# A change to a kernel

A Trainium2 kernel in Tile. Each change is traced through the code before it is run; then its result is given, and at the end why.

## The inputs

From the reference program:

~~~python
D_MODEL = 1024
BATCH = 1
SEQ = 2048
DEPTH = 1
CHUNK = 64
A_LEFT_CHUNKS = 8
A_BAND = (A_LEFT_CHUNKS + 1) * CHUNK
HEAD_DIM = 64
MIX_WIDTH = D_MODEL
A_HEADS = 8
A_WIDTH = A_HEADS * HEAD_DIM
B_HEADS = 4
B_WIDTH = B_HEADS * 2 * HEAD_DIM
A_MAX_REL = 128
A_REL_SIZE = 2 * A_MAX_REL + 1
T5_BUCKETS = 32
T5_MAX_DIST = 128
D_FF = 2816
CONV_WIDTH = 3
Q_BLOCK = 128
RMS_EPS = 1e-6
IN_COLS = 3 * A_WIDTH + 3 * B_WIDTH
kernel_name = "hybrid_chunked_diff_convffn_trunk"
_drawn_inputs = setup_inputs
def setup_inputs(seed: int = 0) -> dict:
    key = jax.random.key(seed)
    ks = jax.random.split(key, 20)
    f32 = jnp.float32
    nrm = lambda k, shape, scale: (jax.random.normal(k, shape, f32) * scale)
    return {
        "x": nrm(ks[0], (BATCH, SEQ, D_MODEL), 1.0),
        "attn_norm_g": 1.0 + nrm(ks[1], (DEPTH, D_MODEL), 0.02),
        "w_in": nrm(ks[2], (DEPTH, D_MODEL, IN_COLS), D_MODEL ** -0.5),
        "a_rel_bias": nrm(ks[3], (DEPTH, A_HEADS, A_REL_SIZE), 0.2),
        "t5_bias": nrm(ks[4], (T5_BUCKETS, 2 * B_HEADS), 0.2),
        "lambda_q1": nrm(ks[5], (DEPTH, HEAD_DIM), 0.1),
        "lambda_k1": nrm(ks[6], (DEPTH, HEAD_DIM), 0.1),
        "lambda_q2": nrm(ks[7], (DEPTH, HEAD_DIM), 0.1),
        "lambda_k2": nrm(ks[8], (DEPTH, HEAD_DIM), 0.1),
        "subln_g": 1.0 + nrm(ks[9], (DEPTH, 2 * HEAD_DIM), 0.02),
        "w_out": nrm(ks[10], (DEPTH, MIX_WIDTH, D_MODEL), MIX_WIDTH ** -0.5),
        "ffn_norm_g": 1.0 + nrm(ks[11], (DEPTH, D_MODEL), 0.02),
        "w_up": nrm(ks[12], (DEPTH, D_MODEL, 2 * D_FF), D_MODEL ** -0.5),
        "conv_w": nrm(ks[13], (DEPTH, CONV_WIDTH, 2 * D_FF), CONV_WIDTH ** -0.5),
        "conv_b": nrm(ks[14], (DEPTH, 2 * D_FF), 0.02),
        "w_down": nrm(ks[15], (DEPTH, D_FF, D_MODEL), D_FF ** -0.5),
        "final_norm_g": 1.0 + nrm(ks[16], (D_MODEL,), 0.02),
    }
def setup_inputs(seed=0):
    import zlib
    import numpy as np
    out = dict(_drawn_inputs(seed))
    spreads = {}
    factors = {'a_rel_bias': 6.279,
     'lambda_q1': 8.0,
     'lambda_k2': 2.745,
     'subln_g': 4.618,
     'ffn_norm_g': 4.076,
     'conv_b': 4.297,
     'final_norm_g': 2.86}
    for name, (base, spread) in spreads.items():
        noise = np.random.default_rng([zlib.crc32(name.encode()), seed]).standard_normal(out[name].shape)
        drawn = base * np.exp(spread * noise) if base else spread * noise
        out[name] = __import__('jax').numpy.asarray(drawn.astype(out[name].dtype))
    for name, factor in factors.items():
        out[name] = (out[name] * factor).astype(out[name].dtype)
    return out
~~~

## The kernel

This version passes the check below. Parts that the changes do not touch are left out, as marked.

~~~python
from contextlib import ExitStack
import concourse.bass as bass
import concourse.tile as tile
from concourse import bass_isa, mybir
from concourse.masks import make_identity
from concourse._compat import with_exitstack
F16 = mybir.dt.float16
F32 = mybir.dt.float32
I32 = mybir.dt.int32
BF16 = mybir.dt.bfloat16
AF = mybir.ActivationFunctionType
ALU = mybir.AluOpType
AX = mybir.AxisListType
PSUM = bass.MemoryType.PSUM
DRAM = bass.MemoryType.DRAM
P = 128
S = 2048
D = 1024
NC = D // P
NT = S // P
TG = 512
NG = S // TG
DFF = 2816
NB = DFF // P
# ... lines 25 to 27 left out
PROF = 383
# ... lines 29 to 38 left out
MB = 3
# ... lines 40 to 55 left out
NK = NB // 2
# ... lines 57 to 77 left out
):
    nc = tc.nc
    V, A = nc.vector, nc.scalar
    const = ctx.enter_context(tc.tile_pool(name="const", bufs=1))
    tiny = ctx.enter_context(tc.tile_pool(name="tiny", bufs=3))
    dram = ctx.enter_context(tc.tile_pool(name="dram", bufs=1, space=DRAM))
    hpool = ctx.enter_context(tc.tile_pool(name="hpool", bufs=4))
    fac = const.tile([P, NC], F32, name="fac")
    nc.gpsimd.memset(fac, 0.0)
# ... lines 87 to 92 stand in the diff
    def rsqrt(dst, ss, n, scale, eps, mul):
        w = tiny.tile([P, 4], F32, name="rs_v", bufs=4)[:, :n]
        y = tiny.tile([P, 4], F32, name="rs_y", bufs=4)[:, :n]
        a = tiny.tile([P, 4], F32, name="rs_a", bufs=4)[:, :n]
        k = 0.5 / (mul * mul)
        V.tensor_scalar(w, ss, scale * k, eps * k, ALU.mult, ALU.add)
        V.tensor_scalar(y.bitcast(I32), w.bitcast(I32), 1, None, ALU.logical_shift_right)
        V.tensor_scalar(y.bitcast(I32), y.bitcast(I32), -1.0, float(0x5F3759DF - 2 ** 22 - 2 ** 31), ALU.mult, ALU.add)
        for it in range(3):
            if n == 1:
                V.scalar_tensor_tensor(a, y, w, y, ALU.mult, ALU.mult)
            else:
                V.tensor_tensor(a, y, y, ALU.mult)
                V.tensor_tensor(a, a, w, ALU.mult)
            V.scalar_tensor_tensor(dst if it == 2 else y, a, 1.5, y, ALU.subtract, ALU.mult)
# ... lines 108 to 130 stand in the diff
        ss = tiny.tile([P, 1], F32, name="ss")
        A.activation(junk, src, AF.Square, accum_out=ss)
# ... lines 133 to 138 stand in the diff
    cb = const.tile([P, 2 * NB], F32, name="cb")
# ... lines 140 to 145 stand in the diff
    nlam = const.tile([P, 1], F32, name="nlam")
    lnk = const.tile([P, 1], F32, name="lnk")
    hT = []
    repf = rep.rearrange("h a b -> h (a b)")
    with ExitStack() as at:
        kv = at.enter_context(tc.tile_pool(name="kv", bufs=8))
        sb = at.enter_context(tc.tile_pool(name="sb", bufs=2))
        wpool = at.enter_context(tc.tile_pool(name="wpool", bufs=1))
        gran = at.enter_context(tc.tile_pool(name="gran", bufs=8))
        ps_mm = at.enter_context(tc.tile_pool(name="ps_mm", bufs=MB, space=PSUM))
# ... lines 156 to 161 stand in the diff
        def granule(name, n=1024, dt=F32):
            shape = [P, n] if dt == F32 else [P, 2, n]
            return gran.tile(shape, dt, name=name, tag="S", bufs=8)
        def to_h(xt, h, t):
            r = tiny.tile([P, 1], F32, name="tn_r")
            hl = granule("hl", D, F16)
# ... lines 168 to 176 left out
        def make_h(tg, xts=None):
            h = hpool.tile([P, 2, NC, TG], F16, name="h")
            hT.append(h)
            for t in range(4):
# ... lines 181 to 187 left out
                if XP(tg, t):
                    nc.gpsimd.tensor_tensor(xs, xt, r.to_broadcast([P, D]), ALU.mult)
                else:
                    A.activation(xs, xt, AF.Copy, scale=r)
                for half in range(2):
                    T = ps_s.tile([P, 4, P], F32, name="T", tag="s")
                    for j in range(4):
                        c = half * 4 + j
                        nc.tensor.transpose(T[:, j], xs[:, c * P:(c + 1) * P], ident)
                    cs = slice(half * 4, half * 4 + 4)
# ... lines 198 to 203 stand in the diff
            nc.scalar.dma_start(cb, conv_b)
            for c in range(4, 8):
                V.tensor_copy(fac[:, c:c + 1], sub)
            lv = sb.tile([P, 4, 64], F32, name="lv", tag="osb", bufs=2)
            nc.scalar.dma_start(lv, lams.rearrange("o (a b) -> o a b", a=4).to_broadcast([P, 4, 64]))
            lj = sb.tile([P, 64], F32, name="lj", tag="osb", bufs=2)
            e = tiny.tile([P, 2], F32, name="e", tag="nb")
            for i in range(2):
                V.tensor_tensor(lj, lv[:, 2 * i], lv[:, 2 * i + 1], ALU.mult)
                V.tensor_reduce(e[:, i:i + 1], lj, AX.X, ALU.add)
            A.activation(e, e, AF.Exp)
            lam = tiny.tile([P, 1], F32, name="lam", tag="sc", bufs=3)
            V.tensor_tensor(lam, e[:, 0:1], e[:, 1:2], ALU.subtract)
            V.tensor_scalar(lam, lam, 0.8 - 0.6, None, ALU.add)
            V.tensor_scalar(nlam, lam, -1.0, None, ALU.mult)
            E = tiny.tile([P, 1], F32, name="lamE", tag="nsc", bufs=3)
            V.tensor_tensor(E, nlam, lam, ALU.max)
# ... lines 221 to 240 stand in the diff
            nc.sync.dma_start(raw, w_in[:, base + 512 * j: base + 512 * j + P].rearrange("(c p) n -> p c n", p=P))
# ... lines 242 to 249 stand in the diff
                A.activation(hl[:, 0], raw, AF.Copy)
                V.tensor_tensor(hl[:, 1], raw, hl[:, 0], ALU.subtract)
            else:
                nc.gpsimd.tensor_tensor(raw, raw, gs.unsqueeze(2).to_broadcast([P, NC, P]), ALU.mult)
                A.activation(hl[:, 0], raw, AF.Copy)
                nc.gpsimd.tensor_tensor(hl[:, 1], raw, hl[:, 0], ALU.subtract)
            w["hl"][j], w["E"][j] = hl, (E, RE)
        def load_bias(w, p):
            (Eq, REq), (Ek, REk), (Ev, _) = (w["E"][j] for j in range(3))
            sc = tiny.tile([P, 1], F32, name="sc", bufs=3)
            V.tensor_scalar(sc, Eq, Ek, 2.0 ** -11, ALU.mult, ALU.mult)
            nsc = tiny.tile([P, 1], F32, name="nsc", bufs=3)
            V.tensor_scalar(nsc, sc, -1.0, None, ALU.mult)
            isc = tiny.tile([P, 1], F32, name="isc", bufs=3)
            V.tensor_scalar(isc, REq, REk, 2.0 ** 11, ALU.mult, ALU.mult)
            w["sc"], w["nsc"] = sc, nsc
            near = kv.tile([P, 2, 256], F32, name="near", bufs=2)
            h0 = 2 * p
            nc.sync.dma_start(
                near, repf[h0:h0 + 2, 127:127 + P * (PROF - 1)]
                .rearrange("h (p m) -> p h m", m=PROF - 1)[:, :, 0:256])
            A.activation(near, near, AF.Copy, scale=isc)
            if p < 4:
                V.tensor_scalar(fac[:, p:p + 1], Ev, 2.0 ** -4, None, ALU.mult)
                far = kv.tile([P, 2, 384], F32, name="far", bufs=1)
                V.tensor_copy(far, near[:, :, 0:1].to_broadcast([P, 2, 384]))
# ... lines 276 to 283 left out
        def project(w, tg, j):
            hl, h = w["hl"][j], hT[tg]
            ps = ps_mm.tile([P, TG], F32, name="mm")
            n = 0
            for c in range(NC):
                for a, b in TERMS:
                    nc.tensor.matmul(ps, lhsT=hl[:, a, c, :], rhs=h[:, b, c, :], start=n == 0, stop=n == 3 * NC - 1)
                    n += 1
            return ps
        def proj_k(w, tg):
            ks = kv.tile([P, 2, TG], F16, name="ks")
# ... lines 295 to 299 left out
        def proj_v(w, tg):
            vs = kv.tile([P, 2, 4, P], F16, name="vs")
            hl, h = w["hl"][2], hT[tg]
            ps = ps_mm.tile([P, 4, P], F32, name="mm")
            for t in range(4):
                n = 0
                for c in range(NC):
                    for a, b in TERMS:
                        nc.tensor.matmul(ps[:, t], lhsT=h[:, a, c, t * P:(t + 1) * P], rhs=hl[:, b, c, :],
                                         start=n == 0, stop=n == 3 * NC - 1)
# ... lines 310 to 397 left out
        def attn_b(p, w, qs, groups, tg):
            osb = sb.tile([P, 4, P], F32, name="osb", bufs=2)
            ssq = tiny.tile([P, 4], F32, name="ssq")
            for t in range(4):
# ... lines 402 to 409 left out
                for f, (a, b) in enumerate(reversed(pieces(0, W, (F,)))):
                    ps = [ps_s.tile([P, 512], F32, name="s") for hd in range(2)]
                    scores([p_[:, :b - a] for p_ in ps], qs, t, groups, a, b)
                    for hd in range(2):
                        if a >= F:
                            bias = w["near"][:, hd, 256 - (W - a):256 - (W - b)]
                        else:
                            bias = w["near"][:, hd, 0:1].to_broadcast([P, b - a])
                        g, a0 = a // 1024, a % 1024
                        V.tensor_tensor_reduce(Sm[hd][g][:, a0:a0 + b - a], ps[hd][:, :b - a], bias, 1.0, m[hd],
                                               ALU.add, ALU.max, mx[:, hd, f:f + 1])
                        m[hd] = mx[:, hd, f:f + 1]
                for hd in range(2):
                    V.tensor_scalar(nb[:, hd:hd + 1], m[hd], w["nsc"], lnk, ALU.mult, ALU.add)
                    for g in range(len(gr)):
                        A.activation(Sm[hd][g], Sm[hd][g], AF.Exp, bias=nb[:, hd:hd + 1], scale=w["sc"],
                                     accum_out=l[:, hd, g:g + 1])
                    if len(gr) == 2:
                        V.tensor_tensor(l[:, hd, 0:1], l[:, hd, 0:1], l[:, hd, 1:2], ALU.add)
                rl = tiny.tile([P, 2], F32, name="rl")
                V.reciprocal(rl, l[:, :, 0])
# ... lines 431 to 433 left out
                for g, (a, b) in enumerate(gr):
                    n = b - a
                    if BP(i, g):
                        A.activation(Sm[1][g], Sm[1][g], AF.Copy, scale=ratio)
                        nc.gpsimd.tensor_tensor(Sm[0][g], Sm[0][g], Sm[1][g], ALU.add)
                    else:
                        V.scalar_tensor_tensor(Sm[0][g], Sm[1][g], ratio, Sm[0][g], ALU.mult, ALU.add)
                    hl = sb.tile([P, 2, n], F16, name="phl", tag="HL", bufs=2)
                    A.activation(hl[:, 0], Sm[0][g], AF.Copy)
                    nc.gpsimd.tensor_tensor(hl[:, 1], Sm[0][g], hl[:, 0], ALU.subtract)
                    pt = sb.tile([P, 2, n // P, P], F16, name="pt", tag="PT", bufs=3)
                    nc.sync.dma_start_transpose(pt.rearrange("p a b q -> p (a b) q"),
                                                hl.rearrange("p a w -> p (a w)"))
                    for j in range(n // P):
                        kt = a // P + j
                        vs = groups[kt // 4][1]
                        for k_, (a_, c_) in enumerate(TERMS):
# ... lines 451 to 453 left out
                A.activation(o, osb[:, t], AF.Square, accum_out=ssq[:, t:t + 1])
                if t == 3:
                    r = tiny.tile([P, 4], F32, name="rb")
                    rsqrt(r, ssq, 4, 1.0 / P, EPS, 2.0 ** 11)
                    V.tensor_tensor(osb, osb, r.unsqueeze(2).to_broadcast([P, 4, P]), ALU.mult)
                    store_oT(p, tg, osb)
                yield
        wam = const.tile([P, NC], F32, name="wam")
        wo, oinv = [], []
        def scan_wo():
# ... lines 464 to 472 stand in the diff
            for c in range(NC):
                if c % 4 == 0:
                    hl = hpool.tile([P, 2, 4, D], F16, name="wohl", tag="h")
                raw = wpool.tile([P, D], F32, name="woraw", tag="wraw", bufs=2)
                nc.sync.dma_start(raw, w_out[c * P:(c + 1) * P, :])
                split(hl[:, 0, c % 4], hl[:, 1, c % 4], raw, gs[:, c:c + 1])
                wo.append(hl[:, :, c % 4])
        def out_proj(pc):
            for t in range(4):
                ss = tiny.tile([P, 2], F32, name="ss2")
                xs = []
                for sd in range(2):
                    i = (2 * pc + sd) * 4 + t
                    oT = wpool.tile([P, 2, NC - 1, P], F16, name="oT", tag="whl", bufs=4)
                    nc.sync.dma_start(oT, oTd[i])
                    lhs = [oT[:, :, c] for c in range(NC - 1)] + [oTl[2 * pc + sd][:, :, t]]
                    xt = kv.tile([P, D], F32, name="x1k", tag="qs", bufs=2) if pc and sd else \
                        wpool.tile([P, D], F32, name="x1", tag="wraw", bufs=2)
                    nc.sync.dma_start(xt, x[i * P:(i + 1) * P, :])
                    ps = [ps_mm.tile([P, TG], F32, name="omm", tag="mm") for n in range(2)]
                    for n in range(2):
                        k = 0
                        for c, oc in enumerate(lhs):
                            for a, b in TERMS:
                                nc.tensor.matmul(ps[n], lhsT=oc[:, a], rhs=wo[ORDER[c]][:, b, n * TG:(n + 1) * TG],
                                                 start=k == 0, stop=k == 3 * NC - 1)
                                k += 1
                        xn = xt[:, n * TG:(n + 1) * TG]
                        V.scalar_tensor_tensor(xn, ps[n], oinv[0], xn, ALU.mult, ALU.add)
                    nc.gpsimd.dma_start(x1d[i], xt)
                    xn = granule("xn")
                    A.activation(xn, xt, AF.Square, accum_out=ss[:, sd:sd + 1])
                    xs.append((xt, xn))
                r = tiny.tile([P, 2], F32, name="r2")
                rsqrt(r, ss, 2, 1.0 / D, EPS, 256.0)
                for sd, (xt, xn) in enumerate(xs):
                    A.activation(xn, xt, AF.Copy, scale=r[:, sd:sd + 1])
                H = slice(0, TG), slice(TG, D)
# ... lines 511 to 516 left out
                for op, n, src, eng in ((0, 2, L, nc.gpsimd), (2, 1, R[:, H[1]], V), (3, 2, T12, V), (5, 2, T34, V)):
                    hl = gran.tile([P, n, 2, TG], F16, name="hl", tag="S", bufs=8)
                    s3 = src.rearrange("p (n d) -> p n d", n=n)
                    A.activation(hl[:, :, 0], s3, AF.Copy)
                    eng.tensor_tensor(hl[:, :, 1], s3, hl[:, :, 0], ALU.subtract)
                    nc.sync.dma_start(
                        td[pc, op:op + n, t * P:(t + 1) * P].rearrange("n t a d -> t n (a d)"),
                        hl.rearrange("p n a d -> p n (a d)"))
                yield
        def weights():
            return {"hl": {}, "E": {}}
# ... lines 528 to 556 left out
        for n, p in enumerate(ORDER):
# ... lines 558 to 569 left out
            first = out_proj(0)
            for tg in range(NG):
# ... lines 572 to 582 left out
                else:
                    for k in LAST[tg - 2]:
                        if k:
                            attend(tiles, k)
                        else:
                            next(first)
# ... lines 589 to 591 left out
    ea = const.tile([P, NB], F32, name="ea")
    pw = const.tile([P, NK], F32, name="pw")
    def down_scale(k1):
        t = tiny.tile([P, NK], F32, name="ds_t", bufs=1)[:, :k1]
        a1 = tiny.tile([P, 1], F32, name="ds_a1", bufs=1)
        a2 = tiny.tile([P, 1], F32, name="ds_a2", bufs=1)
# ... lines 598 to 625 stand in the diff
            for c in range(4):
                for a, b in TERMS:
                    nc.tensor.matmul(ps, lhsT=hl[:, a, wop, c * P:(c + 1) * P], rhs=Tt[:, b, c, :],
                                     start=start and k == 0, stop=k == 11, skip_group_check=not start)
                    k += 1
        def tmp():
            return uy.tile([P, TG], F32, name="tmp", bufs=4)
# ... lines 633 to 639 left out
        def wd_scan(kb, c, raw):
            if c == 0:
                wdm[kb] = tiny.tile([P, 4], F32, name="wd_m", bufs=2)
            V.tensor_reduce(wdm[kb][:, c:c + 1], raw, AX.XYZ, ALU.max, apply_absolute_value=True)
            if c == 3:
                V.tensor_reduce(wdm[kb][:, 0:1], wdm[kb], AX.X, ALU.max)
                pow2_floor(pw[:, kb:kb + 1], wdm[kb][:, 0:1], 2.0 ** -60)
                wds[kb] = tiny.tile([P, 1], F32, name="wd_sc", bufs=2)
                V.reciprocal(wds[kb], pw[:, kb:kb + 1])
                V.tensor_scalar(wds[kb], wds[kb], 2.0 ** 12, None, ALU.mult)
        def hi(dst, src, scale):
            A.activation(dst, src, AF.Copy, scale=scale)
        def lo(dst, src, scale, h):
            V.scalar_tensor_tensor(dst, src, scale, h, ALU.mult, ALU.subtract)
        class Quarter:
            def __init__(self, kb, c):
                self.kb, self.c, self.raw = kb, c, wd_fetch(kb, c)
            def hi1(self):
                self.hl = uy.tile([P, 2, 7, P], F16, name="wdhl", bufs=1)
                hi(self.hl[:, 0, 0], self.raw[:, 0, 0], wds[self.kb])
                hi(self.hl[:, 0, 1:3], self.raw[:, 1], wds[self.kb])
            def lo1(self):
                lo(self.hl[:, 1, 0], self.raw[:, 0, 0], wds[self.kb], self.hl[:, 0, 0])
                lo(self.hl[:, 1, 1:3], self.raw[:, 1], wds[self.kb], self.hl[:, 0, 1:3])
            def sums(self):
                B11, B12, B21, B22 = (self.raw[:, b, h] for b in range(2) for h in range(2))
                nc.gpsimd.tensor_tensor(B11, B12, B11, ALU.subtract)
                nc.gpsimd.tensor_tensor(B12, B22, B12, ALU.subtract)
                nc.gpsimd.tensor_tensor(B22, B22, B11, ALU.subtract)
                nc.gpsimd.tensor_tensor(B21, B21, B22, ALU.subtract)
            def hi2(self):
                hi(self.hl[:, 0, 3:7], self.raw.rearrange("p b h n -> p (b h) n"), wds[self.kb])
            def lo2(self):
                lo(self.hl[:, 1, 3:7], self.raw.rearrange("p b h n -> p (b h) n"), wds[self.kb], self.hl[:, 0, 3:7])
            def store(self):
                nc.sync.dma_start(wdd[self.kb, :, self.c], self.hl)
        class Weights:
            def __init__(self, b):
                self.b = b
                self.gm = tiny.tile([P, 2], F32, name="gm", bufs=4)
                self.edge = [tiny.tile([P, 2], F32, name="edge", bufs=6) for j in range(2)]
            def fetch(self):
                b = self.b
                self.raw = wr_.tile([P, 2, NC, P], F32, name="wuraw", bufs=1)
                for j in range(2):
# ... lines 685 to 705 stand in the diff
                for j in range(2):
# ... lines 707 to 721 stand in the diff
                nc.gpsimd.tensor_tensor(Sx[:, n], a, b, op)
                self.parts = ((0, 2, A1), (2, 1, A22), (3, 4, Sx.rearrange("p n d -> p (n d)")))
            def part(self, k, low):
                o0, n, src = self.parts[k]
                if k == 0 and not low:
                    self.hl = wu[self.b % 2].tile([P, 2, 7, TG], F16, name="wuhl")
                dst = self.hl[:, :, o0:o0 + n].rearrange("p a n d -> p a (n d)")
                if low:
# ... lines 730 to 741 stand in the diff
                    self.part(k, False)
                    self.part(k, True)
        Lc, Rc = slice(2, 2 + TG), slice(2 + TG, 2 + D)
        class Piece:
            def __init__(self, b, pc):
                self.b, self.pc, self.u = b, pc, ups[b]
            def halo(self):
                self.U = [uy.tile([P, D + 2], F32, name="U", bufs=4) for j in range(2)]
                for j in range(2):
                    if self.pc == 0:
# ... lines 752 to 754 left out
            def edges(self):
                if self.pc == 0:
                    for j in range(2):
                        nc.gpsimd.tensor_copy(self.u.edge[j], self.U[j][:, D:D + 2])
            def product(self, s):
                hl, pc = self.u.hl, self.pc
                if s in (0, 1, 2, 3, 5):
                    ps = ps_f.tile([P, TG], F32, name="mm")
# ... lines 763 to 765 left out
                wop, top = ((0, 0), (4, 4), (5, 5), (3, 3), (1, 1), (2, 6), (6, 2))[s]
                product(ps, hl, pc, wop, top, start=s not in (4, 6))
            def evict(self, s):
                if s == 0:
                    self.s1 = tmp()
                    A.activation(self.s1, self.m1, AF.Copy)
                elif s == 1:
                    self.u2 = tmp()
                    V.tensor_tensor(self.u2, self.m6, self.s1, ALU.add)
                elif s == 2:
                    self.u3 = tmp()
                    V.tensor_tensor(self.u3, self.m7, self.u2, ALU.add)
                elif s == 3:
                    V.tensor_tensor(self.U[1][:, Rc], self.m5, self.u3, ALU.add)
                elif s == 4:
                    A.activation(self.U[0][:, Lc], self.m1, AF.Copy)
                elif s == 5:
                    V.tensor_tensor(self.U[1][:, Lc], self.m4, self.u3, ALU.add)
                else:
                    V.tensor_tensor(self.U[0][:, Rc], self.m5, self.u2, ALU.add)
            def conv(self, j, tap):
                if tap == 2:
                    Y = uy.tile([P, D], F32, name="Y", bufs=YB)
                    if j:
                        self.val = Y
                    else:
                        self.G = Y
                    cj = j * NB + self.b
                    A.activation(Y, self.U[j][:, 2:], AF.Identity, bias=cb[:, cj:cj + 1],
                                 scale=self.u.taps[j][:, 2:3])
                else:
                    Y = self.val if j else self.G
                    V.scalar_tensor_tensor(Y, self.U[j][:, tap:D + tap], self.u.taps[j][:, tap:tap + 1], Y,
                                           ALU.mult, ALU.add)
            def silu(self):
                A.activation(self.G, self.G, AF.Silu)
            def gate(self):
                V.tensor_tensor(self.G, self.G, self.val, ALU.mult)
# ... lines 804 to 830 stand in the diff
                w = None if n < 2 or n // 2 + 1 >= NB else ups[n // 2 + 1]
                early, late = w if n % 2 == 0 else None, w if n % 2 else None
                x = Piece(b, pc)
                x.product(0)
                if prev:
                    prev.evict(6)
# ... lines 837 to 845 stand in the diff
                x.evict(0)
# ... lines 847 to 907 stand in the diff
            prev.conv(0, 2)
            prev.conv(1, 0)
            prev.conv(0, 1)
            prev.conv(0, 0)
# ... lines 912 to 918 stand in the diff
        gops, xs_, wl, jp = pools[0], pools[1], pools[2:6], pools[6]
        wd, tails, nt = [], [], [0]
        def tail():
            nt[0] += 1
            n = nt[0] - 1
            return tails[n % T0 if n < T1 else (n - T1 + T0) % len(tails)]
        for kb in range(NK):
            if kb < 7:
                pool, tag = (hpool, "h") if kb in (0, 1, 5, 6) else (tpool[{2: 0, 3: 2, 4: 1}[kb]], "t")
                slot = pool.tile([P, 8192], F16, name="wd", tag=tag)
                tails.append(slot[:, 7168:].bitcast(F32))
            else:
                slot = wl[kb - 7].tile([P, 7168], F16, name="wd", tag="w")
            hl = slot[:, :7168].rearrange("p (c a o n) -> p c a o n", c=4, a=2, o=7)
            nc.sync.dma_start(hl, wdd[kb])
            wd.append(hl)
        def load_g(q, kb, scale):
# ... lines 936 to 939 left out
            nc.gpsimd.tensor_tensor(S[:, 0], raw[:, 0], raw[:, 2], ALU.add)
# ... lines 941 to 943 left out
            g = gops.tile([P, 2, 7, P], F16, name="ghl", bufs=5)
            split(g[:, 0, 0:3], g[:, 1, 0:3], raw[:, 1:4], scale[:, kb:kb + 1])
            split(g[:, 0, 3:7], g[:, 1, 3:7], S, scale[:, kb:kb + 1])
            return g
        def down(q, k0, k1, scale):
            ps = [ps_f.tile([P, TG], F32, name="mm") for _ in range(7)]
            ops = ((0, 0), (4, 6), (5, 4), (3, 3), (1, 5), (2, 1), (6, 2))
            last = k1 - (LASTK if q == NT // 2 - 1 else 1)
            g = {}
            order = [(kb, m) for kb in range(k0, last) for m in range(7)]
            order += [(kb, m) for ms in (range(5), range(5, 7)) for kb in range(last, k1) for m in ms]
            for kb, m in order:
                if kb not in g:
                    g[kb] = load_g(q, kb, scale)
                go, wo_ = ops[m]
                for k, (a, c_) in enumerate(TERMS):
                    nc.tensor.matmul(ps[m].rearrange("p (c n) -> p c n", c=4), lhsT=g[kb][:, a, go],
                                     rhs=wd[kb][:, :, c_, wo_],
                                     start=kb == k0 and k == 0, stop=kb == k1 - 1 and k == 2)
            return ps
        def add(xt, ps, iv):
            m1, m6, m7, m5, m4, m2, m3 = ps
            x11, x12, x21, x22 = xt[:, 1, :TG], xt[:, 1, TG:], xt[:, 0, :TG], xt[:, 0, TG:]
            s1, u2, u3 = tail(), tail(), tail()
            A.activation(s1, m1, AF.Copy, scale=iv)
            V.scalar_tensor_tensor(u2, m6, iv, s1, ALU.mult, ALU.add)
            nc.gpsimd.tensor_tensor(x11, x11, s1, ALU.add)
            V.scalar_tensor_tensor(u3, m7, iv, u2, ALU.mult, ALU.add)
            nc.gpsimd.tensor_tensor(x12, x12, u2, ALU.add)
            V.scalar_tensor_tensor(x22, m5, iv, x22, ALU.mult, ALU.add)
            V.scalar_tensor_tensor(x12, m5, iv, x12, ALU.mult, ALU.add)
            nc.gpsimd.tensor_tensor(x21, x21, u3, ALU.add)
            nc.gpsimd.tensor_tensor(x22, x22, u3, ALU.add)
            V.scalar_tensor_tensor(x21, m4, iv, x21, ALU.mult, ALU.add)
            V.scalar_tensor_tensor(x11, m2, iv, x11, ALU.mult, ALU.add)
            V.scalar_tensor_tensor(x12, m3, iv, x12, ALU.mult, ALU.add)
        fg = None
        for q in range(NT // 2):
            first = q == 0
            sc, iv = scales[0 if first else 1]
            ps = down(q, 0, K1S if first else NK, sc)
            xt = xs_.tile([P, 2, D], F32, name="xt", tag="x")
            nc.sync.dma_start(xt, x1d[2 * q:2 * q + 2].rearrange("i p d -> p i d"))
            add(xt, ps, iv)
            if first:
                sc, iv = scales[1]
                add(xt, down(q, K1S, NK, sc), iv)
            if first:
                fg = jp.tile([P, D], F32, name="fg")
                nc.scalar.dma_start(fg, g_fin.to_broadcast([P, D]))
            H = slice(0, TG), slice(TG, D)
            for sd in (0, 1):
                ss = tiny.tile([P, 2], F32, name="ss")
                for h in range(2):
                    y = jp.tile([P, TG], BF16, name="y", bufs=2)
                    A.activation(y, xt[:, sd, H[h]], AF.Square, accum_out=ss[:, h:h + 1])
                V.tensor_tensor(ss[:, 0:1], ss[:, 0:1], ss[:, 1:2], ALU.add)
                r = tiny.tile([P, 1], F32, name="r_f")
                rsqrt(r, ss[:, 0:1], 1, 1.0 / D, EPS, 1.0)
# ... lines 1003 to 1006 left out
                        nc.sync.dma_start(out[i * P:(i + 1) * P, H[h]], xt[:, sd, H[h]])
                if i < NT - 1:
                    nc.sync.dma_start(out[i * P:(i + 1) * P, :], xt[:, sd])
def kernel(**inputs):
# ... lines 1011 to 1017 stand in the diff
        return v.reshape(n, P).T
    lay = {
        "x": a["x"].reshape(S, D),
        "attn_norm_g": cols(a["attn_norm_g"], NC),
        "w_in": a["w_in"][0],
        "rel_rev": a["a_rel_bias"][0][:, ::-1],
        "t5_t": a["t5_bias"].T,
# ... lines 1025 to 1027 left out
        "ffn_norm_g": cols(a["ffn_norm_g"], NC),
        "w_up": a["w_up"][0],
        "conv_w": a["conv_w"][0].reshape(3, 2 * NB, P).transpose(2, 1, 0),
        "conv_b": cols(a["conv_b"], 2 * NB),
        "w_down": a["w_down"][0],
        "final_norm_g": a["final_norm_g"].reshape(1, D),
# ... lines 1034 to 1036 left out
    for name, v in lay.items():
        v = _np.ascontiguousarray(v)
        arrays[f"in_{name}_dram"] = v
        args.append(nc.dram_tensor(f"in_{name}_dram", v.shape, _mybir.dt.from_np(v.dtype), kind="ExternalInput").ap())
    args.append(nc.dram_tensor("out_dram", (S, D), F32, kind="ExternalOutput").ap())
# ... lines 1042 to 1044 left out
    return r.results[0]["out_dram"].reshape(1, S, D)
~~~

## The check

Each version is built for the chip and then run in the instruction-level simulator with its race detector on. The run must end, and the outputs must be finite and agree with the reference within bounds. A version can fail by a data race, a semaphore race, a deadlock, NaN or inf, wrong values, a read of memory that it has not written, or a refusal by the build. The simulator fills memory that was never written with NaN and refuses most reads of bytes that still belong to an earlier tile. Tile gives a tile its slot at its first write; tiles of one tag take their slots in the order in which the code first writes them, while other ready work may be reordered; a deadlock over slots is found when the kernel is built.

## Change 1, to the kernel above

~~~diff
--- before.py
+++ after.py
@@ -87,6 +87,8 @@
     A.activation(fac, fac, AF.Square)
     ident = const.tile([P, P], F32, name="ident")
     make_identity(nc, ident)
+    ones = const.tile([P, P], F32, name="ones")
+    V.memset(ones, 1.0)
     def pow2_floor(dst, src, least):
         V.tensor_scalar(dst, src, least, None, ALU.max)
         V.tensor_scalar(dst.bitcast(I32), dst.bitcast(I32), 0x7F800000, None, ALU.bitwise_and)
@@ -108,23 +110,25 @@
     def split(hi, lo, src, scale):
         A.activation(hi, src, AF.Copy, scale=scale)
         V.scalar_tensor_tensor(lo, src, scale, hi, ALU.mult, ALU.subtract)
-    def weight_scale(raw, f, top, least=2.0 ** -40):
-        C = f.shape[1]
-        if len(raw.shape) > 2:
-            am = tiny.tile([P, 8], F32, name="ws_am")[:, :C]
-            V.tensor_reduce(am, raw, AX.X if len(raw.shape) == 3 else AX.XY, ALU.max, apply_absolute_value=True)
-        else:
-            am = raw
-        V.tensor_tensor(am, am, f, ALU.mult)
-        a1 = tiny.tile([P, 1], F32, name="ws_a1")
-        V.tensor_reduce(a1, am, AX.X, ALU.max, apply_absolute_value=True)
-        a2 = tiny.tile([P, 1], F32, name="ws_a2")
-        nc.gpsimd.partition_all_reduce(a2, a1, P, bass_isa.ReduceOp.max)
+    def root_floor(dst, ss, least):
+        V.tensor_scalar(dst, ss, least, None, ALU.max)
+        V.tensor_scalar(dst.bitcast(I32), dst.bitcast(I32), 1, None, ALU.logical_shift_right)
+        V.tensor_scalar(dst.bitcast(I32), dst.bitcast(I32), float(0x1FC00000), None, ALU.add)
+        V.tensor_scalar(dst.bitcast(I32), dst.bitcast(I32), 0x7F800000, None, ALU.bitwise_and)
+    def row_squares(raw, gmax, junk):
+        ss = tiny.tile([P, 1], F32, name="ws_ss")
+        A.activation(junk, raw, AF.Square, scale=gmax, accum_out=ss)
+        return ss
+    def all_rows(ss, bank):
+        m = bank()
+        nc.tensor.matmul(m[:, :1], lhsT=ones, rhs=ss, start=True, stop=True)
+        return m[:, :1]
+    def scale_of(total, f, top, least):
         E = tiny.tile([P, 1], F32, name="ws_E", bufs=8)
-        pow2_floor(E, a2, least)
+        root_floor(E, total, least)
         RE = tiny.tile([P, 1], F32, name="ws_RE", bufs=8)
         V.reciprocal(RE, E)
-        gs = tiny.tile([P, 8], F32, name="ws_gs")[:, :C]
+        gs = tiny.tile([P, 8], F32, name="ws_gs")[:, :f.shape[1]]
         V.tensor_scalar(gs, f, RE, top, ALU.mult, ALU.mult)
         return E, RE, gs
     def norm_scale(r, src, junk):
@@ -133,6 +137,9 @@
         rsqrt(r, ss, 1, 1.0 / D, EPS, 1024.0)
     ga = const.tile([P, NC], F32, name="ga")
     nc.sync.dma_start(ga, g_attn)
+    gam = const.tile([P, 1], F32, name="gam")
+    V.tensor_reduce(gam, ga, AX.X, ALU.max, apply_absolute_value=True)
+    gfm = const.tile([P, 1], F32, name="gfm")
     gf = const.tile([P, NC], F32, name="gf")
     sub = const.tile([P, 1], F32, name="sub")
     cw = const.tile([P, 2 * NB, 3], F32, name="cw")
@@ -140,6 +147,7 @@
     x1d = dram.tile([NT, P, D], F32, name="x1d")
     oTd = dram.tile([NT, P, 2, NC - 1, P], F16, name="oTd")
     rep = dram.tile([16, P, PROF], F32, name="rep")
+    prof = dram.tile([16, PROF], F32, name="prof")
     td = dram.tile([2, 7, TG, 2, TG], F16, name="td")
     wdd = dram.tile([NK, P, 4, 2, 7, P], F16, name="wdd")
     gd = dram.tile([NB, P, S], F32, name="gd")
@@ -156,6 +164,8 @@
         ps_s = at.enter_context(tc.tile_pool(name="ps_s", bufs=7 - MB, space=PSUM))
         ps_o = at.enter_context(tc.tile_pool(name="ps_o", bufs=1, space=PSUM))
         o_bank, o_n = ps_o.tile([P, 4, P], F32, name="o"), [0]
+        def bank_a():
+            return ps_mm.tile([P, P], F32, name="am", tag="mm")
         def o_tile():
             o_n[0] += 1
             return o_bank[:, o_n[0] % 4]
@@ -198,6 +208,7 @@
                     split(h[:, 0, cs, t * P:(t + 1) * P], h[:, 1, cs, t * P:(t + 1) * P], T, 1.0)
         def make_lambda():
             nc.scalar.dma_start(gf, g_ffn)
+            V.tensor_reduce(gfm, gf, AX.X, ALU.max, apply_absolute_value=True)
             nc.scalar.dma_start(sub, subln)
             V.tensor_scalar(sub, sub, 0.8 * 2.0 ** -11, None, ALU.mult)
             nc.scalar.dma_start(cw, conv_w)
@@ -221,20 +232,24 @@
             V.tensor_scalar(E, E, float(S), 1.0, ALU.mult, ALU.add)
             V.tensor_scalar(E.bitcast(I32), E.bitcast(I32), 23, None, ALU.logical_shift_right)
             V.tensor_scalar(lnk, E.bitcast(I32), -127.0 - 14.0, -LN14 / 14.0, ALU.add, ALU.mult)
+        def replicate(h0, rows):
+            nc.gpsimd.dma_start(prof[h0:h0 + 8], rows)
+            nc.gpsimd.dma_start(rep[h0:h0 + 8].rearrange("h p j -> p h j"),
+                                prof[h0:h0 + 8].unsqueeze(0).to_broadcast([P, 8, PROF]))
         def make_profiles():
             rr = sb.tile([8, 257], F32, name="rr", tag="PT", bufs=3)
             nc.gpsimd.dma_start(rr, rel_rev)
             pa = sb.tile([8, PROF], F32, name="pa", tag="HL", bufs=2)
             V.tensor_copy(pa[:, 0:127], rr[:, 0:1].to_broadcast([8, 127]))
             V.tensor_copy(pa[:, 127:PROF], rr[:, 0:256])
-            nc.gpsimd.dma_start(rep[0:8], pa.unsqueeze(1).to_broadcast([8, P, PROF]))
+            replicate(0, pa)
         def make_profiles_b():
             t5 = sb.tile([8, 32], F32, name="t5", tag="PT", bufs=3)
             nc.gpsimd.dma_start(t5, t5_t)
             pb = sb.tile([8, PROF], F32, name="pb", tag="HL", bufs=2)
             for j0, j1, k in T5_RUNS:
                 V.tensor_copy(pb[:, j0:j1], t5[:, k:k + 1].to_broadcast([8, j1 - j0]))
-            nc.gpsimd.dma_start(rep[8:16], pb.unsqueeze(1).to_broadcast([8, P, PROF]))
+            replicate(8, pb)
         def fetch_w(p, j):
             base = p * P if p < 4 else 1536 + (p - 4) * P
             raw = wpool.tile([P, NC, P], F32, name="wraw", bufs=2)
@@ -242,8 +257,10 @@
             return raw
         def load_w(w, p, j, first=False, raw=None):
             raw = raw or fetch_w(p, j)
-            E, RE, gs = weight_scale(raw, ga, 2.0 ** 13)
             hl = wpool.tile([P, 2, NC, P], F16, name="whl", bufs=4)
+            ss = row_squares(raw, gam, hl.rearrange("p a c n -> p (a c n)").bitcast(F32)
+                             .rearrange("p (c n) -> p c n", c=NC))
+            E, RE, gs = scale_of(all_rows(ss, bank_a), ga, 2.0 ** 13, 2.0 ** -80)
             if first:
                 for c in range(NC):
                     V.tensor_scalar(raw[:, c], raw[:, c], gs[:, c:c + 1], None, ALU.mult)
@@ -464,9 +481,13 @@
             for c in range(NC):
                 raw = wpool.tile([P, D], F32, name="woraw", tag="wraw", bufs=2)
                 nc.sync.dma_start(raw, w_out[c * P:(c + 1) * P, :])
-                V.tensor_reduce(wam[:, c:c + 1], raw, AX.X, ALU.max, apply_absolute_value=True)
+                A.activation(raw, raw, AF.Square, accum_out=wam[:, c:c + 1])
         def load_wo():
-            E, RE, gs = weight_scale(wam, fac, 2.0 ** 13, least=2.0 ** -90)
+            ss = tiny.tile([P, 1], F32, name="ws_ss")
+            V.tensor_tensor(wam, wam, fac, ALU.mult)
+            V.tensor_tensor(wam, wam, fac, ALU.mult)
+            V.tensor_reduce(ss, wam, AX.X, ALU.add)
+            E, RE, gs = scale_of(all_rows(ss, bank_a), fac, 2.0 ** 13, 2.0 ** -120)
             iv = const.tile([P, 1], F32, name="oinv")
             V.tensor_scalar(iv, E, 2.0 ** -13, None, ALU.mult)
             oinv.append(iv)
@@ -598,28 +619,23 @@
         e2 = ea.rearrange("p (k two) -> p k two", two=2)
         V.tensor_tensor(t, e2[:, :k1, 0], e2[:, :k1, 1], ALU.max)
         V.tensor_tensor(t, t, pw[:, :k1], ALU.mult)
-        V.tensor_reduce(a1, t, AX.X, ALU.max)
-        nc.gpsimd.partition_all_reduce(a2, a1, P, bass_isa.ReduceOp.max)
+        V.tensor_tensor(t, t, t, ALU.mult)
+        V.tensor_reduce(a1, t, AX.X, ALU.add)
+        root_floor(a2, all_rows(a1, bank_f), 2.0 ** -120)
         iv = const.tile([P, 1], F32, name=f"dinv{k1}")
-        V.tensor_scalar(iv, a2, 2.0 ** -24, None, ALU.mult)
+        V.tensor_scalar(iv, a2, 2.0 ** -23, None, ALU.mult)
         V.reciprocal(a1, a2)
         sc = const.tile([P, k1], F32, name=f"gsc{k1}")
-        V.tensor_scalar(sc, pw[:, :k1], a1, 2.0 ** 12, ALU.mult, ALU.mult)
+        V.tensor_scalar(sc, pw[:, :k1], a1, 2.0 ** 11, ALU.mult, ALU.mult)
         return sc, iv
     tpool = [ctx.enter_context(tc.tile_pool(name=f"tpool{i}", bufs=1, reuse_waits="tile")) for i in range(3)]
     ps_f = ctx.enter_context(tc.tile_pool(name="ps_f", bufs=8, space=PSUM, reuse_waits="tile"))
+    def bank_f():
+        return ps_f.tile([P, TG], F32, name="am", tag="mm")
     with ExitStack() as fx:
         wr_ = fx.enter_context(tc.tile_pool(name="wr", bufs=1, reuse_waits="tile"))
         wu = [fx.enter_context(tc.tile_pool(name=f"wu{i}", bufs=1, reuse_waits="tile")) for i in range(2)]
         uy = fx.enter_context(tc.tile_pool(name="uy", bufs=1, reuse_waits="tile"))
-        T = {}
-        for k, op in enumerate((0, 4, 5, 3, 1, 6, 2, 7, 11, 12, 10, 8, 13, 9)):
-            if k % 2 == 0:
-                pool, tag = {2: (tpool[0], "t"), 3: (tpool[2], "t"), 4: (tpool[1], "t")}.get(k // 2, (hpool, "h"))
-                slot = pool.tile([P, 2, 2, 4, TG], F16, name="T", tag=tag)
-            nc.sync.dma_start_transpose(slot[:, k % 2].rearrange("p a c t -> p (a c) t"),
-                                        td[op // 7, op % 7].rearrange("t a d -> t (a d)"))
-            T[op] = slot[:, k % 2]
         def product(ps, hl, pc, wop, top, start=True):
             Tt = T[pc * 7 + top]
             k = 0
@@ -685,21 +701,14 @@
                     (nc.scalar if b in WQ else nc.sync).dma_start(
                         self.raw[:, j],
                         w_up[:, j * DFF + b * P: j * DFF + (b + 1) * P].rearrange("(c p) n -> p c n", p=P))
-            def scale1(self):
-                am = tiny.tile([P, 8], F32, name="ws_am")
-                V.tensor_reduce(am, self.raw.rearrange("p j c n -> p c j n"), AX.XY, ALU.max, apply_absolute_value=True)
-                V.tensor_tensor(am, am, gf, ALU.mult)
-                a1 = tiny.tile([P, 1], F32, name="ws_a1")
-                V.tensor_reduce(a1, am, AX.X, ALU.max, apply_absolute_value=True)
-                self.a2 = tiny.tile([P, 1], F32, name="ws_a2")
-                nc.gpsimd.partition_all_reduce(self.a2, a1, P, bass_isa.ReduceOp.max)
-            def scale2(self):
-                E = tiny.tile([P, 1], F32, name="ws_E", bufs=8)
-                pow2_floor(E, self.a2, 2.0 ** -40)
-                RE = tiny.tile([P, 1], F32, name="ws_RE", bufs=8)
-                V.reciprocal(RE, E)
-                self.gs = tiny.tile([P, 8], F32, name="ws_gs")
-                V.tensor_scalar(self.gs, gf, RE, 2.0 ** 12, ALU.mult, ALU.mult)
+            def scan(self):
+                self.Sx = wr_.tile([P, 4, TG], F32, name="Sx", bufs=1)
+                self.ss = row_squares(self.raw, gfm, self.Sx.rearrange("p n d -> p (n d)")
+                                      .rearrange("p (j c n) -> p j c n", j=2, c=NC))
+            def total(self):
+                self.ss = all_rows(self.ss, bank_f)
+            def factors(self):
+                E, RE, self.gs = scale_of(self.ss, gf, 2.0 ** 12, 2.0 ** -80)
                 inv = tiny.tile([P, 1], F32, name="uinv")
                 V.tensor_scalar(inv, E, 2.0 ** -20, None, ALU.mult)
                 self.taps = []
@@ -707,15 +716,13 @@
                     tp = tiny.tile([P, 3], F32, name="taps", bufs=6)
                     V.tensor_scalar(tp, cw[:, j * NB + self.b], inv, None, ALU.mult)
                     self.taps.append(tp)
-            def scaled(self, j):
-                nc.gpsimd.tensor_tensor(self.raw[:, j], self.raw[:, j],
-                                        self.gs.unsqueeze(2).to_broadcast([P, NC, P]), ALU.mult)
+            def scaled(self, c0, c1):
+                for c in range(c0, c1):
+                    A.activation(self.raw[:, :, c], self.raw[:, :, c], AF.Copy, scale=self.gs[:, c:c + 1])
             def sums(self, n):
                 A1 = self.raw[:, 0].rearrange("p c n -> p (c n)")
                 A2 = self.raw[:, 1].rearrange("p c n -> p (c n)")
                 A11, A12, A21, A22 = A1[:, :TG], A1[:, TG:], A2[:, :TG], A2[:, TG:]
-                if n == 0:
-                    self.Sx = wr_.tile([P, 4, TG], F32, name="Sx", bufs=1)
                 Sx = self.Sx
                 a, b, op = ((A21, A22, ALU.add), (Sx[:, 0], A11, ALU.subtract), (A11, A21, ALU.subtract),
                             (A12, Sx[:, 1], ALU.subtract))[n]
@@ -730,12 +737,14 @@
                     nc.gpsimd.tensor_tensor(dst[:, 1], src, dst[:, 0], ALU.subtract)
                 else:
                     A.activation(dst[:, 0], src, AF.Copy)
-            def all(self):
+            def first(self):
                 self.fetch()
-                self.scale1()
-                self.scale2()
-                for j in range(2):
-                    self.scaled(j)
+                self.scan()
+                ss = tiny.tile([P, 1], F32, name="ws_a2")
+                nc.gpsimd.partition_all_reduce(ss, self.ss, P, bass_isa.ReduceOp.max)
+                self.ss = ss
+                self.factors()
+                self.scaled(0, NC)
                 for n in range(4):
                     self.sums(n)
                 for k in range(3):
@@ -804,27 +813,37 @@
             def store(self):
                 b, pc = self.b, self.pc
                 nc.sync.dma_start(gd[b, :, pc * D:(pc + 1) * D], self.G)
-            def maxima(self):
-                b, pc, gm = self.b, self.pc, self.u.gm
-                V.tensor_reduce(gm[:, pc:pc + 1], self.G, AX.X, ALU.max, apply_absolute_value=True)
-                if pc == 0:
+            def squares(self):
+                A.activation(self.val, self.G, AF.Square, accum_out=self.u.gm[:, self.pc:self.pc + 1])
+            def bounds(self):
+                b, gm = self.b, self.u.gm
+                if self.pc == 0:
                     return
                 gx = tiny.tile([P, 1], F32, name="gx")
-                V.tensor_reduce(gx, gm, AX.X, ALU.max)
-                pow2_floor(ea[:, b:b + 1], gx, 2.0 ** -60)
+                V.tensor_tensor(gx, gm[:, 0:1], gm[:, 1:2], ALU.add)
+                root_floor(ea[:, b:b + 1], gx, 2.0 ** -120)
                 if b in (2 * K1S - 1, NB - 1):
                     scales.append(down_scale((b + 1) // 2))
         scales = []
         ups = {b: Weights(b) for b in range(2)}
         for b in range(2):
-            ups[b].all()
+            ups[b].first()
         for c in range(4):
             wd_scan(0, c, wd_fetch(0, c))
+        nq = Quarter(0, 0)
+        T = {}
+        for k, op in enumerate((0, 4, 5, 3, 1, 6, 2, 7, 11, 12, 10, 8, 13, 9)):
+            if k % 2 == 0:
+                pool, tag = {2: (tpool[0], "t"), 3: (tpool[2], "t"), 4: (tpool[1], "t")}.get(k // 2, (hpool, "h"))
+                slot = pool.tile([P, 2, 2, 4, TG], F16, name="T", tag=tag)
+            nc.sync.dma_start_transpose(slot[:, k % 2].rearrange("p a c t -> p (a c) t"),
+                                        td[op // 7, op % 7].rearrange("t a d -> t (a d)"))
+            T[op] = slot[:, k % 2]
         ups[2] = Weights(2)
         seq = [(0, 0), (1, 0), (0, 1), (1, 1)] + [(b, pc) for b in range(2, NB) for pc in range(2)]
         ET = mybir.EngineType
         with tc.manual_schedule(engines={ET.PE, ET.DVE, ET.Activation, ET.Pool, ET.SP}):
-            prev, nq = None, Quarter(0, 0)
+            prev = None
             for n, (b, pc) in enumerate(seq):
                 q = nq
                 scan = (n // 4 + 1, n % 4) if n // 4 + 1 < NK else None
@@ -837,9 +856,11 @@
                     prev.edges()
                     prev.conv(1, 1)
                 if early:
-                    early.scale1()
+                    early.scan()
                 if late:
                     late.part(0, False)
+                    late.sums(2)
+                    late.sums(3)
                 x.product(1)
                 raw = wd_fetch(*scan) if scan else None
                 x.halo()
@@ -847,61 +868,62 @@
                 if prev:
                     prev.conv(0, 2)
                     prev.conv(1, 0)
-                q.hi1()
-                q.lo1()
                 if late:
                     late.part(0, True)
                     late.part(1, False)
                 x.product(2)
+                if early:
+                    early.total()
                 x.evict(1)
+                q.hi1()
+                q.lo1()
                 if prev:
                     prev.conv(0, 1)
-                if early:
-                    early.scale2()
-                    early.scaled(0)
-                q.sums()
                 if late:
                     late.part(1, True)
                     late.part(2, False)
                 x.product(3)
                 x.evict(2)
+                q.sums()
+                if early:
+                    early.factors()
                 if prev:
                     prev.conv(0, 0)
-                q.hi2()
-                if early:
-                    early.scaled(1)
                 if late:
                     late.part(2, True)
                 x.product(4)
                 x.evict(3)
                 if prev:
                     prev.silu()
-                q.lo2()
                 if early:
-                    early.sums(0)
-                    early.sums(1)
+                    early.scaled(0, NC // 2)
+                if n % 2 and n // 2 + 2 < NB:
+                    if n >= 3:
+                        ups[n // 2 + 2] = Weights(n // 2 + 2)
+                    ups[n // 2 + 2].fetch()
                 x.product(5)
                 x.evict(4)
+                q.hi2()
                 if prev:
                     prev.gate()
                 if scan:
                     wd_scan(*scan, raw)
-                q.store()
                 if early:
-                    early.sums(2)
-                    early.sums(3)
+                    early.scaled(NC // 2, NC)
                 x.product(6)
                 x.evict(5)
-                x.conv(1, 2)
+                q.lo2()
+                q.store()
                 if prev:
                     prev.store()
-                    prev.maxima()
+                    prev.squares()
+                    prev.bounds()
+                if early:
+                    early.sums(0)
+                    early.sums(1)
+                x.conv(1, 2)
                 if n + 1 < len(seq):
                     nq = Quarter((n + 1) // 4, (n + 1) % 4)
-                if n % 2 and n // 2 + 2 < NB:
-                    if n >= 3:
-                        ups[n // 2 + 2] = Weights(n // 2 + 2)
-                    ups[n // 2 + 2].fetch()
                 prev = x
             prev.evict(6)
             prev.conv(1, 1)
@@ -912,7 +934,8 @@
             prev.silu()
             prev.gate()
             prev.store()
-            prev.maxima()
+            prev.squares()
+            prev.bounds()
     with ExitStack() as dx:
         pools = [dx.enter_context(tc.tile_pool(name=n, bufs=1, reuse_waits="tile"))
                  for n in ("gops", "xs", "wl0", "wl1", "wl2", "wl3", "junk")]
@@ -1011,7 +1034,7 @@
     import numpy as _np
     import concourse.bacc as _bacc
     import concourse.tile as _tile
-    from concourse import mybir as _mybir
+    from concourse import bass_isa, mybir as _mybir
     from concourse.bass_utils import run_bass_kernel_spmd as _run
     a = {k: _np.asarray(v) for k, v in inputs.items()}
     def cols(v, n):
~~~

### Trace

1. Hunks in order.
   - `ones` [P,P] is added in const.
   - `weight_scale` becomes `root_floor`, `row_squares`, `all_rows` and `scale_of`.
   - `gam`, `gfm` and the DRAM tile `prof` are new.
   - `bank_a` uses ps_mm tag "mm", and `replicate` goes through `prof`.
   - `load_w` allocates `hl` earlier and uses it as junk.
   - `scan_wo`/`load_wo` use squares.
   - `down_scale` has new constants, and `bank_f` uses ps_f tag "mm".
   - The T loads move below `first()`.
   - In `Weights`: `scan`/`total`/`factors`, `scaled` by chunk, and `Sx` allocated in `scan`.
   - `squares` writes `self.val`; `bounds` fills `ea`.
   - The manual schedule is reordered.

2. `root_floor` arithmetic. For x = 2^e(1+m) the shifted bits plus 127·2^22 give (e+254)·2^22 + m/2. With even e the exponent is e/2; with odd e it is (e-1)/2 plus half a mantissa. The mask leaves E = 2^floor(e/2), so E ≤ sqrt(x) < 2E. The constant 0x1FC00000 is exact in fp32. Rounding the integer sum to 24 bits can matter only just below a power of two, and there it gives a neighbouring power that is equally usable. The least values 2^-80 and 2^-120 are normal numbers.

3. Can the f16 weights overflow? `row_squares` sums (raw·gmax)², and |f| ≤ gmax, so each |raw·f| < 2E. With top 2^13 the values stay below 2^14; with top 2^12 they stay below 2^13, and four-term sums stay below 2^15. Both are under 65504.

4. Is `first()` wrong to use `ReduceOp.max` where the others sum? The largest row sum still bounds every element, and all partitions receive the same E. `inv` uses that same E with 2^-20, so the scale cancels exactly.

5. Precision with the larger E. A `w_in` slice has 131072 elements, rms 1/32, so sqrt(total) is about 12 and E = 8. Weights become about 32, with lo parts near 2^-7, far above f16's 2^-24 spacing. From `sc` the product of the q and k eviction scales is implied; q·2^4/Eq gives about 2, which is still fine. For wo, `fac` is about 0.5 on chunks 0-3 and 0.0018 on 4-7; E is about 8, so the small side is near 0.057. Its split error is about 2^-25, relative 2^-21. That is harmless.

6. `all_rows`: `ones` is memset by VectorE before use. The matmul takes fp32 [P,P] and fp32 [P,1] from SBUF into its own PSUM tile with start and stop set. Only column 0 is written and only column 0 is read, by VectorE. Each output row sums the same terms, so E agrees over partitions, as a contraction over partitions needs. The tile owns its bank, so `start=True` clears nobody's has_written bits.

7. `load_w` junk: `hl` is [P,2,8,128] F16, 2048 elements, bitcast to 1024 F32, then [P,8,128], matching raw. The squares are written by ScalarE and later overwritten by the F16 values. Does taking the whl slot earlier tie a knot? Between the old and new first write come the one-bank matmul, small VectorE work and the scaling of `raw`. That bank's holders stand earlier in the code, so no wait points forward in what is printed.

8. `replicate`: `pa` [8,383] goes to `prof[0:8]`, then [128,8,383] with step 0 first goes to the `h p j -> p h j` view. Shapes match. Two DMAs on one queue are not ordered by the queue, as the Trainium skill's DMA page says. Here `prof` is a tracked DRAM tile, so the second waits on the first's semaphore. Rows 8:16 are disjoint from 0:8. A repeated source is allowed.

9. `load_wo`: `wam[:, c]` is the row's sum of w². Two multiplications by `fac` give w²·fac², reduced over c and then over partitions. `gs` is fac·RE·2^13 and `oinv` is E·2^-13, consistent. The in-place Square destroys only a scan copy, and `load_wo` fetches raw again.

10. `down_scale`: |g| < 2·ea and t = max(ea)·pw ≤ sqrt(total) < 2·a2, so |g|·pw < 4·a2. Times 2^11/a2 this is < 2^13, the former bound. Weight scale is 2^12/pw, so the product is 2^23/a2, and `iv` = a2·2^-23 matches. Scaled g is typically 1 to 2, so the splits remain accurate. `bank_f` is defined after `down_scale` but before its first call.

11. T moves: `product` looks T up when called, and T is assigned before the schedule starts. `first()` touches no T. `Quarter(0, 0)` still follows `wd_fetch(0,3)`, so the raw tile order holds.

12. Weights pipeline.
    - n=1 fetches ups[2]. n=2: scan, total, factors, scaled 0:4 and 4:8, sums 0 and 1.
    - n=3: part(0,False) finds `parts` set by sums(1). Then sums 2 and 3 run, the remaining parts follow, and part(2,True) precedes `ups[3].fetch()`, so the single raw slot is free in program order.
    - n=4: scan takes Sx after part(2,True) of n=3 read it. A middle trip, n=20/21 with b=11, is alike.
    - Last fetch: n=39 gives b=21, and n=41 gives 22, rejected. hl in wu[b%2] for b=3 at n=5 follows the last use of ups[1] at n=3.

13. Could the PSUM ring jam? A piece opens m1, m6, m7, m5 and m4, plus one total on even trips, and `down_scale` takes one more on the trip that calls it: seven at most. The total's bank is read in `factors`, after product(3). Eight later tiles never pass an open one, and every reader stands before the reuse.

14. Cross-engine order inside the schedule. PE's `total` waits on ScalarE's `scan`, which waits on the raw DMA and on Pool reads of the previous trip. evict(1) and `factors` come later. All waits point backwards. The taps (6 bufs) of ups[3] at n=4 take those of ups[0], last used at n=3.

15. `squares` writes `val` after `gate` read it; G is only read, by the store and by Square. `x.conv(1, 2)` now stands after it, so even with Y slots for only one piece val's slot is free. Each pc fills its own gm column, and both exist before `bounds` adds them. The value of `YB` is not printed.

16. Quarter: lo2 and store now follow `wd_scan`. At n=7 `wd_scan` makes wds[2] in the slot of wds[0], last read at n=3, while lo2 uses wds[1]. The next hi1 comes after the store in order. The bufs of `wd_fetch` are not printed, but the new `nq` fetch follows lo2.

17. Weighing: no fault was found. The riskiest new access is `Sx` as square junk beside the still-pending sums. It is closed because `early.scan()` stands after the previous trip's `late.part(2, True)`, and sums(2)/(3) of a weight run before the next scan. Space grows by about 0.5 KiB for `ones`. The forecast is a pass, with some residue for unprinted scaling lines and builder checks.

Verdict before the run: it passes the check (chance of passing: 86 in 100).

### Result

The version passed the check.

## Why change 1 passed

A near version deadlocked:

~~~text
DeadlockException: Deadlock detected!
Tile wuhl_17887 (needed by I-17889, InstActivation from kernel.py::120) is waiting for a slot of tag 'wuhl' (without tag= or offset=, a tile's tag is its name) of pool 'wu0' (bufs=1); all of that tag's slots are held by wuhl_17474.
If the tiles on a line above must be live at the same time, raise bufs= for their tag or give some of them another tag.
  line 1065, in kernel: with _tile.TileContext(nc, schedule_with_timeline_sim=True) as tc:
~~~

From that version to this one:

~~~diff
--- before.py
+++ after.py
@@ -703,6 +703,6 @@
                         w_up[:, j * DFF + b * P: j * DFF + (b + 1) * P].rearrange("(c p) n -> p c n", p=P))
             def scan(self):
-                self.hl = wu[self.b % 2].tile([P, 2, 7, TG], F16, name="wuhl")
-                self.ss = row_squares(self.raw, gfm, self.hl.rearrange("p a o d -> p (a o d)").bitcast(F32)[:, :2 * D]
+                self.Sx = wr_.tile([P, 4, TG], F32, name="Sx", bufs=1)
+                self.ss = row_squares(self.raw, gfm, self.Sx.rearrange("p n d -> p (n d)")
                                       .rearrange("p (j c n) -> p j c n", j=2, c=NC))
             def total(self):
@@ -724,6 +724,4 @@
                 A2 = self.raw[:, 1].rearrange("p c n -> p (c n)")
                 A11, A12, A21, A22 = A1[:, :TG], A1[:, TG:], A2[:, :TG], A2[:, TG:]
-                if n == 0:
-                    self.Sx = wr_.tile([P, 4, TG], F32, name="Sx", bufs=1)
                 Sx = self.Sx
                 a, b, op = ((A21, A22, ALU.add), (Sx[:, 0], A11, ALU.subtract), (A11, A21, ALU.subtract),
@@ -733,4 +731,6 @@
             def part(self, k, low):
                 o0, n, src = self.parts[k]
+                if k == 0 and not low:
+                    self.hl = wu[self.b % 2].tile([P, 2, 7, TG], F16, name="wuhl")
                 dst = self.hl[:, :, o0:o0 + n].rearrange("p a n d -> p a (n d)")
                 if low:
~~~

The tightest place is the moment when `ups[2]` takes the single `wuhl` slot of `wu[0]`, because `ups[0]` is still in use at n=2: `seq` puts (0, 1) there.

In the near version `scan` made `self.hl` and squared into it. At n=2 `early.scan()` for b=2 stands after only `x.product(0)`, while products 1 to 6 of the same trip still read the `hl` of `ups[0]`. `early.total()` on the PE needs that scan and stands before `x.product(3)`. So the scan waits for product 6, and product 6 stands behind a matmul that waits for the scan. The message names the waiting InstActivation I-17889, pool `wu0`, `bufs=1` and the holder `wuhl_17474`. That these are b=2 and b=0, and that the PE order closes the cycle, is likely; the message prints neither.

The passing version squares into `Sx` and makes `wuhl` at `if k == 0 and not low:`. For b=2 that runs at n=3, after product 6 of n=2, while the piece (1, 1) reads `wu[1]`. `Sx` is free at each scan because the previous block's `part(2, True)` is behind it, for b=2 the one that `first()` runs for b=1. From b=3 on, the slot's former owner has finished before the scan, so n=2 is the sensitive trip. The rule comes from the message and from the order of the code.

On a chip. No chip run of this version is shown, and a pass in the simulator leaves that open.

The trace in hindsight. The forecast was right. Step 12 decided it, with step 14's backward waits; Step 12 is incomplete: it tests `wuhl` for "b=3 at n=5", two trips after `ups[1]` ends, and passes over b=2 at n=3, one trip after `ups[0]` ends. That is the tile which the near version asked for already in the scan at n=2, where it likely stopped. Step 17 names `Sx` and its true closing line, but not the `wuhl` slot. Step 5's q and k scales and step 10's typical size of g rest on estimates; step 15 leaves `YB` open and step 16 the `bufs` of `wd_fetch`. The pass settles these for this build and input: no slot deadlock and values within the bounds.

To carry over. When a scratch write is moved earlier in a manually scheduled loop, find the former owner of its `bufs=1` slot on the irregular first trips, and check that its last reader does not stand behind an instruction that needs that write.
